# A change to a kernel

A Trainium2 kernel in raw Bass. Each change is traced through the code before it is run; then its result is given, and at the end why.

## The inputs

From the reference program:

~~~python
D_MODEL = 1024
BATCH = 1
SEQ = 1024
DEPTH = 1
DEC_BATCH = 8
DEC_SEQ = 4
PAST_LEN = 8192
PAGE_SIZE = 128
D_CONV = D_MODEL // 2
D_POOL = D_MODEL - D_CONV
D_MIX = D_CONV + D_POOL
CONV_WIDTH = 31
CONV_CTX = CONV_WIDTH - 1
CONV_HEADS = 8
POOL_WINDOWS = (2, 4, 8, 16)
N_POOL_GROUPS = len(POOL_WINDOWS)
POOL_GROUP = D_POOL // N_POOL_GROUPS
POOL_CTX = max(POOL_WINDOWS) - 1
N_MEM = 256
X_HEADS = 4
X_HEAD_DIM = D_MODEL // X_HEADS
D_FF = 4 * D_MODEL
LN_EPS = 1e-5
DN_ALPHA = (2.0 * DEPTH) ** 0.25
DN_BETA = (8.0 * DEPTH) ** -0.25
kernel_name = "hybrid_conv_pool_xattn_decoder_step"
_drawn_inputs = setup_inputs
def setup_inputs(seed: int = 0) -> dict:
    key = jax.random.key(seed)
    ks = iter(jax.random.split(key, 40))
    nrm = lambda shape, scale: jax.random.normal(next(ks), shape, jnp.float32) * scale
    d_in = 2 * D_CONV + D_POOL
    return {
        "x_prompt": nrm((BATCH, SEQ, D_MODEL), 1.0),
        "x_sample": nrm((DEC_BATCH, DEC_SEQ, D_MODEL), 1.0),
        "mem_prompt": nrm((BATCH, N_MEM, D_MODEL), 1.0),
        "cache_mem_k": nrm((DEPTH, DEC_BATCH, N_MEM, X_HEADS, X_HEAD_DIM), 1.0),
        "cache_mem_v": nrm((DEPTH, DEC_BATCH, N_MEM, X_HEADS, X_HEAD_DIM), DN_BETA),
        "state_conv": nrm((DEPTH, DEC_BATCH, CONV_CTX, D_CONV), 0.5),
        "state_pool": nrm((DEPTH, DEC_BATCH, POOL_CTX, D_POOL), 1.0),
        "w_in": nrm((DEPTH, D_MODEL, d_in), D_MODEL ** -0.5),
        "b_in": nrm((DEPTH, d_in), 0.02),
        "conv_w": nrm((DEPTH, CONV_WIDTH, D_CONV), CONV_WIDTH ** -0.5),
        "conv_b": nrm((DEPTH, D_CONV), 0.02),
        "gn_g": 1.0 + nrm((DEPTH, D_CONV), 0.02),
        "gn_b": nrm((DEPTH, D_CONV), 0.02),
        "pool_w": nrm((DEPTH, N_POOL_GROUPS, POOL_GROUP, POOL_GROUP), POOL_GROUP ** -0.5),
        "pool_scale": 1.0 + nrm((DEPTH, D_POOL), 0.1),
        "w_out": nrm((DEPTH, D_MIX, D_MODEL), D_MIX ** -0.5 * DN_BETA),
        "ln1_g": 1.0 + nrm((DEPTH, D_MODEL), 0.02),
        "ln1_b": nrm((DEPTH, D_MODEL), 0.02),
        "xq_w": nrm((DEPTH, D_MODEL, D_MODEL), D_MODEL ** -0.5),
        "xk_w": nrm((DEPTH, D_MODEL, D_MODEL), D_MODEL ** -0.5),
        "xv_w": nrm((DEPTH, D_MODEL, D_MODEL), D_MODEL ** -0.5 * DN_BETA),
        "xo_w": nrm((DEPTH, D_MODEL, D_MODEL), D_MODEL ** -0.5 * DN_BETA),
        "ln2_g": 1.0 + nrm((DEPTH, D_MODEL), 0.02),
        "ln2_b": nrm((DEPTH, D_MODEL), 0.02),
        "w1": nrm((DEPTH, D_MODEL, D_FF), D_MODEL ** -0.5),
        "b1": nrm((DEPTH, D_FF), 0.02),
        "w2": nrm((DEPTH, D_FF, D_MODEL), D_FF ** -0.5 * DN_BETA),
        "b2": nrm((DEPTH, D_MODEL), 0.02),
        "ln3_g": 1.0 + nrm((DEPTH, D_MODEL), 0.02),
        "ln3_b": nrm((DEPTH, D_MODEL), 0.02),
    }
def setup_inputs(seed=0):
    import zlib
    import numpy as np
    out = dict(_drawn_inputs(seed))
    spreads = {}
    factors = {'b_in': 2.689,
     'conv_b': 6.293,
     'gn_g': 21.4,
     'gn_b': 22.128,
     'ln1_g': 2.729,
     'ln1_b': 2.741,
     'ln2_g': 2.706,
     'ln2_b': 2.747,
     'b1': 4.62,
     'b2': 18.826,
     'ln3_g': 7.581,
     'ln3_b': 8.015,
     'pool_scale': 3.84}
    for name, (base, spread) in spreads.items():
        noise = np.random.default_rng([zlib.crc32(name.encode()), seed]).standard_normal(out[name].shape)
        drawn = base * np.exp(spread * noise) if base else spread * noise
        out[name] = __import__('jax').numpy.asarray(drawn.astype(out[name].dtype))
    for name, factor in factors.items():
        out[name] = (out[name] * factor).astype(out[name].dtype)
    return out
~~~

## The kernel

This version passes the check below. Parts that the changes do not touch are left out, as marked.

~~~python
from contextlib import ExitStack
import concourse.bass as bass
from concourse import mybir
P = 128
D = 1024
NB = D // P
TP = 1024
SB, ST = 8, 4
TS = SB * ST
T = TP + TS
D_CONV = 512
CB = D_CONV // P
# ... lines 13 to 16 left out
PCTX = 15
NMEM = 256
HEADS = 4
FF = 4096
FFG = 4
GB = FF // P // FFG
ALPHA = 2.0 ** 0.25
SCALE = 256.0 ** -0.5
EPS = 1e-5
CHUNKS = ((0, 384), (384, 768), (768, 1056))
TILES = tuple(128 * t for t in range(8)) + (T - P,)
NT = len(TILES)
PIECES = [(slice(k, k + 2), *CHUNKS[0]) for k in range(0, NB, 2)]
PIECES += [(slice(k, k + 4), *c) for c in CHUNKS[1:] for k in range(0, NB, 4)]
SLAB = NB * P
EXT = TP + CTX
DEXT = ST + CTX
PEXT = TP + PCTX
DPEXT = ST + PCTX
# ... lines 36 to 43 left out
for _name, _n in (("conv_w", CB * TAPS), ("b_in", 12), ("conv_b", 4), ("gn_g", 4), ("gn_b", 4), ("pool_scale", 4),
                  ("ln1_g", 8), ("ln1_b", 8), ("ln2_g", 8), ("ln2_b", 8), ("ln3_g", 8), ("ln3_b", 8),
                  ("b1", 32), ("b2", 8), ("ramp", 4 * 16), ("eps", 1), ("half", 62)):
# ... lines 47 to 51 left out
SIX = {b: 1 for b in range(6)}
LN_MEAN = {6: 2, 7: 1}
ROWS = (NB, NB, NB - 1)
SUMMED = (0, 7, 14, 20)
E2_LAST = (("E2L", 2), ("E2L", 5), ("E2M", 0), ("E2M", 3), ("E2L", 2), ("E2L", 5), ("E2N", 7), ("E2M", 3))
def times(n, banks):
    return {b: n * k for b, k in banks.items()}
LINEAR = (times(4, SIX), (2, 5))
SCORE, TURNED, VALUES, DSCORE, DTURNED, DPICK = (6, 7, 0), (1, 4), (2, 5), 3, 5, 2
BY_CHUNK = {2: 0}
UP = FF // P
S_ST = S_FF + UP
# ... lines 64 to 66 left out
VU = (UP - NB) // 2
# ... lines 68 to 74 left out
HT = T // 2
FORMS = ("11", "s2", "s1", "s3", "s4", "12", "22")
FORM_HIGHS = (0, 2, 5, 6, 3, 1, 4)
KEPT = UP - NB
# ... lines 79 to 87 left out
def mapped(banks):
    return {ATT_BANKS[b]: n for b, n in banks.items()}
ONE_BANK = ({0: 4, 3: 4}, (0, 3))
HALVES = (times(4, {0: 1, 1: 1, 3: 1, 4: 1}), ())
MEAN_AT = ((6, 7, 4, 5), (3, 6, 7, 4), (4, 5, 6, 7))
RSTD_AT = ((4, 5, 6, 7), (4, 5, 6, 7), (1, 2, 6, 7))
ONE_EACH = [{b: 1 for b in at} for at in (*MEAN_AT, *RSTD_AT)]
E1_STAGE = ("E1", "E1B", "E1C", "E1D")
STAGES = [("IN", times(6, SIX), (2, 5)), ("K", *ONE_BANK), ("V", {0: 1, 1: 1, 3: 1, 4: 1}, (3, 4)),
          ("PM", {b: 3 for b in POOL_BANKS}, ()), ("E1", SIX, (5,)), ("GM", {6: 1}, ()),
          ("M0", ONE_EACH[0], ()), ("M1", ONE_EACH[1], ()), ("M2", ONE_EACH[2], ()), ("E1B", SIX, (5,)), ("GV", {6: 1}, ()),
          ("R0", ONE_EACH[3], ()), ("E1C", SIX, (5,)), ("R1", ONE_EACH[4], ()), ("E1D", SIX, (5,)), ("R2", ONE_EACH[5], ()),
          ("E2", *HALVES), ("E2L", {2: 2, 5: 2}, (5,)), ("C1", LN_MEAN, ()), ("T1", SIX, ()),
          ("E2M", {0: 1, 3: 2}, (3,)), ("E2N", {7: 1}, ()),
          ("XQ", *LINEAR), ("ATT", {6: 6, 7: 5, 0: 5, 1: 8, 4: 8, 2: 8, 5: 8}, ()), ("DS", {DSCORE: 1}, (DSCORE,)),
          ("C2", {6: 1, 7: 1}, ()), ("DEC", {DTURNED: 1, DPICK: 1, 6: 2, 7: 2}, tuple(range(8))),
# ... lines 104 to 110 stand in the diff
    FREED[_name], FILLED[_name] = dict(_n), dict(_f)
    for _b, _k in _uses.items():
        _n[_b] += _k
        _f[_b] += 0 if _b in _silent else _k
def decoder_step(nc, hidden, xT, memT, slabs, pool_w, params, consts, conv_state, pool_state, dec_kv,
                 yT, kT, v_out, conv_p, conv_s, pool_p, pool_s):
    f32, f32r = mybir.dt.float32, mybir.dt.float32r
    ALU = mybir.AluOpType
    ACT = mybir.ActivationFunctionType
    AX = mybir.AxisListType.X
    ctx = ExitStack()
    BASE = 16512
    O_XH = BASE
# ... lines 124 to 126 left out
    O_KV = O_W + 6 * SLAB * 4
# ... lines 128 to 156 left out
    dkv = at("dec_kv", [P, 3, ST, 512], f32, O_XH)
# ... lines 158 to 164 left out
    gsel = at("gn_select", [P, 6, P // 2], f32, O_S + 2048)
    parts = [s[:, k, 0:TP] for k in range(2)] + [at("tap_part", [P, TP], f32, O_KV + 2 * T * 4)[:]]
    sums = at("window_sums", [P, 2, T], f32, O_KV)
    acc = at("ffn_sum", [P, NB, T], f32, O_KV)
    relu = at("relu", [P, 2, T], f32, O_KV + NB * T * 4)
    s3 = at("ln3_scratch", [P, 4, T], f32, O_XH)
# ... lines 171 to 199 left out
    inv128, inv_d, ident = con[:, 0:P], con[:, P:2 * P], con[:, 2 * P:3 * P]
    def col(name, i=0, n=1):
        c = COLS[name] + i
        return par[:, c:c + n] if isinstance(c, int) else par[:, bass.ds(c, n)]
    banks = ctx.enter_context(nc.psum_tensor("bank", [P, 8, 512], f32))
    ps = [banks[:, b, :] for b in range(8)]
    conv_sum = banks[:, 6:8, :].rearrange("p b n -> p (b n)")
    sems = {}
    def sem(name):
        if name not in sems:
            sems[name] = ctx.enter_context(nc.semaphore(name))
        return sems[name]
    full = [sem(f"bank_full{b}") for b in range(8)]
    free = [sem(f"bank_free{b}") for b in range(8)]
    split_done, used = sem("split_done"), sem("slab_used")
    class Own:
        def __init__(self, eng, name):
            self.eng, self.sem, self.n = eng, sem(name), 0
        def done(self, ins):
            ins.then_inc(self.sem, 1)
            self.n += 1
            return self.n
        def wait(self, n=None):
            self.eng.wait_ge(self.sem, self.n if n is None else n)
        def link(self, ins):
            self.done(ins)
            self.wait()
# ... lines 227 to 235 left out
    def over_blocks(ap, n=NB):
        return ap.unsqueeze(1).broadcast_to([P, n, ap.shape[-1]])
    def slab_arrived(eng, stage, n, p, c, i, last=2):
# ... lines 239 to 241 left out
        else:
            eng.wait_ge(full[b], FILLED[stage][b] + i + 1)
# ... lines 244 to 286 left out
    def _(sp):
# ... lines 288 to 345 left out
        sp.wait_ge(full[VALUES[1]], FILLED["ATT"][VALUES[1]] + 8)
# ... lines 347 to 351 left out
        def hidden_out(j):
# ... lines 353 to 355 left out
            sp.dma_start(hidden[:, UP + j, :], block_high(j).bitcast(f32)).then_inc(sem(f"hidden_out{p}"), 16)
# ... lines 357 to 434 left out
    def _(pool):
        high_done = sem("high_done")
        own = Own(pool, "pool_own")
        one = ones[:].broadcast_to([P, SLAB])
        pool.memset(ones[:], 1.0).then_inc(sem("one_set"), 1)
        pool.wait_ge(sem("one_set"), 1)
        def split(n, p, turn, own=0, slots=(wh, wl), freed=None, at=None):
# ... lines 442 to 483 left out
        def gated(i):
# ... lines 485 to 489 left out
            pool.tensor_tensor(qf[:, i, CTX + a:EXT], s[:, 3, a:TP], s[:, 2, a:TP], ALU.mult).then_inc(sem("u_done"), 1)
            pool.tensor_tensor(conv_dec(i)[:, :, CTX:DEXT], by_request(s[:, 3, TP:T]), by_request(s[:, 2, TP:T]),
                               ALU.mult).then_inc(sem("u_done"), 1)
# ... lines 493 to 498 left out
        def widen(g, w):
# ... lines 500 to 505 left out
            if w == 1:
                pool.sem_inc(sem("tokens_read"), 1)
        def sample_products(i):
# ... lines 509 to 519 left out
            own.wait()
            pool.sem_inc(sem("sample_products"), 1)
        def window_mean(g):
# ... lines 523 to 534 left out
            pool.sem_inc(sem("delta_done"), 1)
# ... lines 536 to 538 left out
        def tap_add(products, out, part):
            pool.wait_ge(sem("tap_product_k_full"), products)
            own.done(pool.tensor_tensor(parts[out], parts[out], parts[part], ALU.add))
            own.wait()
            pool.sem_inc(sem("tap_added"), 1)
# ... lines 544 to 550 left out
        for g, wn in enumerate(WINDOWS):
            pool.tensor_scalar(col("pool_scale", g), col("pool_scale", g), 1.0 / wn, None, ALU.mult).then_inc(sem("scale_set"), 1)
# ... lines 553 to 609 left out
        pool.tensor_scalar(minus128[:], inv128, -1.0, None, ALU.mult).then_inc(sem("minus_set"), 1)
        def out_split_low(n):
            slot = n % 2
            pool.wait_ge(sem("out_w_high"), n - S_E2)
            pool.sem_inc(high_done, 1)
# ... lines 615 to 621 left out
        def squares_added(c, lo, hi):
            a, z = CHUNKS[c]
            for j in range(lo, hi):
                pool.wait_ge(sem("row_squared"), NB * c + j + 1)
                if j > 1:
                    pool.wait_ge(sem("row_added"), SUMMED[c] + j - 1)
                pool.tensor_tensor(s[:, 1, a:z], s[:, 1, a:z], squares[:, j % 4, a:z], ALU.add).then_inc(sem("row_added"), 1)
# ... lines 629 to 644 left out
        pool.sem_inc(high_done, 1)
# ... lines 646 to 649 left out
        pool.sem_inc(high_done, 1)
# ... lines 651 to 655 left out
        for c, (a, z) in enumerate(CHUNKS):
            if c < 2:
                pool.wait_ge(full[3 + c], FILLED["XQ"][3 + c] + 4)
            else:
                pool.wait_ge(used, S_XQ + 8)
            for b in range(2):
                ins = pool.tensor_tensor(xf[:, b, a:z], xh[:, b, a:z].bitcast(f32), xl[:, b, a:z].bitcast(f32), ALU.add)
                ins.then_inc(sem("x_restored") if c == 2 else sem("x_piece_restored"), 1)
# ... lines 664 to 669 left out
        for h in range(HEADS):
            part = [q[:, 2 * h:2 * h + 2, j, TP:T].bitcast(f32).rearrange("p f (n t) -> p f n t", n=SB) for j in range(2)]
            pool.tensor_tensor(qz[:, 2 * h:2 * h + 2, :, h * ST:(h + 1) * ST], part[0], part[1], ALU.add)\
# ... lines 673 to 676 left out
        for b in VALUES:
            pool.wait_ge(full[b], FILLED["ATT"][b] + 8)
# ... lines 679 to 697 left out
        def ff_low(j):
            pool.wait_ge(sem("out_w_high"), N_BY_ACT + j + 1)
            pool.sem_inc(high_done, 1)
# ... lines 701 to 710 left out
        pool.sem_inc(high_done, 2)
# ... lines 712 to 745 left out
                    form_low(G, 4 + i // 3)
        for j in range(2):
            pool.wait_ge(sem("late_w_high"), j + 1)
            pool.tensor_tensor(wl[:, j, :], raw[:, j, :], wh[:, j, :].bitcast(f32), ALU.subtract).then_inc(split_done, 1)
        for j in range(2, NB):
            pool.wait_ge(sem("late_w_high"), j + 1)
            pool.tensor_tensor(late_low[:, j - 2, :], raw[:, j % 2, :], late_high[:, j - 2, :].bitcast(f32), ALU.subtract)\
                .then_inc(split_done, 1)
        for c, (a, z) in enumerate(CHUNKS):
            for j in range(1, ROWS[c]):
                pool.wait_ge(sem("row_squared"), 24 + (NB * c + j + 1))
                if j > 1:
                    pool.wait_ge(sem("row_added"), 20 + (SUMMED[c] + j - 1))
# ... lines 759 to 764 stand in the diff
        for i, j in enumerate(BY_POOL):
            pool.wait_ge(sem("tail_centred"), i + 1)
            pool.tensor_tensor(acc[:, j, a:z], acc[:, j, a:z], s3[:, 0, a:z], ALU.mult).then_inc(sem("tail_scaled"), 1)
    @block.tensor
    def _(pe):
        def take(b, n):
            if not (isinstance(n, int) and n == 0):
                pe.wait_ge(free[b], n)
        def product(out, w_high, w_low, x_high, x_low, first, last):
            pe.matmul(out, w_high, x_high, start=first, stop=False)
            pe.matmul(out, w_high, x_low, start=False, stop=False)
            return pe.matmul(out, w_low, x_high, start=False, stop=last)
        def slab_chunk(stage, p, c, i, parts, a, z, ready, signal, slots=(wh, wl), slot=None):
            b = 3 * p + c
            slot = p if slot is None else slot
            take(b, FREED[stage][b] + i)
            for k in range(NB):
                if ready:
                    ready(c, k)
                w = slice(k * P, (k + 1) * P)
# ... lines 785 to 820 left out
        with pe.Fori(0, 4) as i:
            for p in range(2):
                pe.wait_ge(sem("split_half"), 2 * i + p + 1)
                take(3 * p, FREED["K"][3 * p] + i)
                for k in range(NB):
                    if k == 4:
                        pe.wait_ge(split_done, S_K + 2 * i + p + 1)
                    w = slice(k * P, (k + 1) * P)
                    last = product(ps[3 * p][:, 0:NMEM], wh[:, p, w], wl[:, p, w], mem[:, 0, k], mem[:, 1, k], k == 0, k == 7)
                last.then_inc(used, 1)
        def pool_map(g):
# ... lines 832 to 834 left out
            for c, (a, z) in enumerate(CHUNKS):
                turn, b = divmod(3 * g + c, 4)
                b = POOL_BANKS[b]
                take(b, FREED["PM"][b] + turn)
# ... lines 839 to 844 left out
        for i in range(2):
            for n in range(4):
                p = n % 2
                pe.wait_ge(sem("split_half"), S_V - S_K + 4 * i + n + 1)
                for mt in range(2):
                    b = 3 * mt + i
                    if n == 0:
                        take(b, FREED["V"][b])
                    if mt == 1 and i == 1:
                        pool_map(n)
                    m = slice(mt * P, (mt + 1) * P)
                    for k in range(2):
                        if mt == 0 and k == 1:
                            pe.wait_ge(split_done, S_V + 4 * i + n + 1)
                        w = slice(k * 512, (k + 1) * 512)
# ... lines 860 to 898 left out
        def gn_spread(stage, c, at_banks, row):
# ... lines 900 to 902 left out
            for i, b in enumerate(at_banks):
                rows = slice(32 * i, 32 * i + 32)
                pe.matmul(ps[b][:, 0:z - a], gsel[rows, 2 * c:2 * c + 2, :], s[rows, row, 0:z - a], start=True, stop=True,
                          tile_position=(32 * i, 0)).then_inc(full[b], 1)
# ... lines 907 to 914 left out
        pe.wait_ge(sem("gn_select"), CB)
# ... lines 916 to 935 left out
        def ln_stats(n, c):
# ... lines 937 to 942 left out
            elif n == 1:
                pe.wait_ge(sem("row_summed"), SUMMED[c + 1])
                pe.wait_ge(sem("row_joined"), NB * (c + 1))
# ... lines 946 to 956 left out
            elif n == 1:
                pe.wait_ge(sem("row_squared"), NB * (c + 1))
                pe.wait_ge(sem("row_added"), SUMMED[c + 1])
# ... lines 960 to 1179 left out
        for j, c in W1_ORDER:
# ... lines 1181 to 1183 left out
            slab_chunk("W1", p, c, j // 2, x_parts, *CHUNKS[c], x_normed(2) if j == 0 else None, used if c == 2 else full[3 * p + c],
# ... lines 1185 to 1187 left out
        def up_product(f):
# ... lines 1189 to 1193 left out
            if f < 4:
                for n in (2 * k, 2 * k + 1):
                    take(n, FREED["UP"][n])
# ... lines 1197 to 1203 left out
            for c in range(2):
                t = slice(c * HT // 2, (c + 1) * HT // 2)
                for kb in range(4):
                    w = slice(kb * P, (kb + 1) * P)
# ... lines 1208 to 1213 left out
        pairs("W1B", S_FF + 4, 0, 2, x_parts)
        def unit_product(U, i):
# ... lines 1216 to 1220 left out
            if f < 4:
                for n in (2 * k, 2 * k + 1):
                    take(n, FREED["ST"][n])
            else:
                pe.wait_ge(sem("st_added"), f - 3)
            for c in range(2):
                out = ps[2 * k + c][:, 0:HT // 2]
                t = slice(c * HT // 2, (c + 1) * HT // 2)
                for kb in range(2):
                    w = slice(kb * P, (kb + 1) * P)
# ... lines 1231 to 1239 left out
        def down_chunk(j, c):
# ... lines 1241 to 1247 left out
            take(b, FREED["W2"][b] + j // 2)
            for k in range(NB):
                if j == 0:
                    hidden_ready(c, k)
                w = slice(k * P, (k + 1) * P)
                last = product(ps[b][:, 0:z - a], high[:, slot, w], low[:, slot, w], *q_parts(k, a, z), k == 0, k == NB - 1)
            last.then_inc(used if c == 2 else full[b], 1)
        def pivot_3(c):
# ... lines 1256 to 1258 left out
            if c:
                pe.wait_ge(sem("row_summed"), 20 + (SUMMED[c]))
            take(b, FREED["C3"][b] + c // 2)
            pe.matmul(ps[b][:, 0:z - a], inv128, acc[:, 0, a:z], start=True, stop=True).then_inc(full[b], 1)
        def stats_3(c):
            a, z = CHUNKS[c]
            mean, var = ps[c][:, 0:z - a], ps[3 + c][:, 0:z - a]
            take(c, FREED["T3"][c])
            whole = c < 2
            pe.wait_ge(sem("row_summed"), 20 + (SUMMED[c + 1]))
            means = pe.matmul(mean, inv_d, s3[:, 0, a:z], start=True, stop=whole)
            pe.wait_ge(sem("row_added"), 20 + (SUMMED[c + 1]))
            take(3 + c, FREED["T3"][3 + c])
            variances = pe.matmul(var, inv_d, s3[:, 1, a:z], start=True, stop=whole)
            pe.wait_ge(sem("row_joined"), 24 + (NB * (c + 1)))
            if not whole:
                means = pe.matmul(mean, inv_d, acc[:, NB - 1, a:z], start=False, stop=True)
            means.then_inc(full[c], 1)
            pe.wait_ge(sem("row_squared"), 24 + (NB * (c + 1)))
# ... lines 1278 to 1283 stand in the diff
                if j == 1:
# ... lines 1285 to 1291 stand in the diff
        def first_high(p):
            act.wait_ge(sem(f"raw_in{p}"), 16)
            act.copy(wh[:, p, :], raw[:, p, :]).then_inc(sem("in_w_high"), 1)
        first_high(0)
        for i, (f, a, z) in enumerate(PIECES):
            if i == 4:
                first_high(1)
            act.wait_ge(sem(f"x_in{i}"), 16)
            act.copy(xh[:, f, a:z], xf[:, f, a:z]).then_inc(sem("x_high"), 1)
        act.wait_ge(sem("mem_in"), 16)
        act.copy(mem[:, 0], memf[:, 1]).then_inc(sem("mem_high"), 1)
        act.wait_ge(sem("const_in"), 32)
        def in_high(n):
            p = n % 2
            act.wait_ge(sem(f"raw_in{p}"), 16 * (n // 2 + 1))
            act.wait_ge(used, n - 1)
            act.copy(wh[:, p, :], raw[:, p, :]).then_inc(sem("in_w_high"), 1)
        def gate_part(i, n, j, func, bias):
            p = n % 2
            for c, (a, z) in enumerate(CHUNKS):
                b = slab_arrived(act, "IN", n, p, c, n // 2)
                act.activation(s[:, j, a:z], ps[b][:, 0:z - a], func, bias=col("b_in", bias)).then_inc(free[b], 1)
# ... lines 1314 to 1319 left out
        def conv_outputs(i):
# ... lines 1321 to 1323 left out
            act.dma_start(conv_s[:, i], conv_dec(i)[:, :, ST:DEXT]).then_inc(sem(f"conv_out{i}"), 16)
        def pool_inputs(g):
            n = POOLED[g]
            p, turn = n % 2, n // 2
            for c, (a, z) in enumerate(CHUNKS):
                b = slab_arrived(act, "IN", n, p, c, turn)
                zp = min(z, TP)
                ins = act.activation(qf[:, CB + g, PCTX + a:PCTX + zp], ps[b][:, 0:zp - a], ACT.Identity,
                                     bias=col("b_in", 2 * CB + g))
                if z > TP:
                    own.done(ins)
                    ins = act.activation(pool_dec(g)[:, :, PCTX:DPEXT], by_request(ps[b][:, zp - a:z - a]),
                                         ACT.Identity, bias=col("b_in", 2 * CB + g))
                ins.then_inc(free[b], 1)
                if z > TP:
                    own.wait()
                    act.wait_ge(free[b], FREED["IN"][b] + turn + 1)
        def pool_outputs(g):
# ... lines 1342 to 1347 left out
            act.dma_start(pool_s[:, g], pool_dec(g)[:, :, ST:DPEXT]).then_inc(sem(f"pool_out{g}"), 16)
# ... lines 1349 to 1352 left out
        def slab_high(n):
# ... lines 1354 to 1357 left out
            for a in range(2):
                act.copy(halves(wh, p)[:, a], raw_slots[k][:, a]).then_inc(sem("mem_w_high"), 1)
        def tap_product(i, n, part):
            act.activation(parts[part], qf[:, i, APART[i][n]:APART[i][n] + TP], ACT.Copy,
                           scale=col("conv_w", TAPS * i + APART[i][n])).then_inc(sem("tap_product_k_full"), 1)
# ... lines 1363 to 1407 left out
        for j in range(NB):
            slab_high(S_K + 2 + j)
            b = slab_arrived(act, "K", S_K + j, j % 2, 0, j // 2, last=0)
            act.copy(kf[:, j, :], ps[b][:, 0:NMEM]).then_inc(sem("tap_product_k_full"), 1)
            act.copy(kh[:, j, :], ps[b][:, 0:NMEM]).then_inc(free[b], 1)
# ... lines 1413 to 1416 left out
        def pool_high(g):
            turn, b = divmod(3 * g + 2, 4)
            b = POOL_BANKS[b]
            act.wait_ge(full[b], FILLED["PM"][b] + turn + 1)
            for c, (a, z) in enumerate(CHUNKS):
                turn, b = divmod(3 * g + c, 4)
                b = POOL_BANKS[b]
                act.wait_ge(full[b], FILLED["PM"][b] + turn + 1)
                act.activation(q[:, CB + g, 0, a:z], ps[b][:, 0:z - a], ACT.Copy, scale=col("pool_scale", g))\
                    .then_inc(sem("mix_high"), 1)
        def v_part(i):
            act.wait_ge(used, S_V + 4 * (i + 1))
            act.wait_ge(full[i], FILLED["V"][i] + 1)
            w = slice(i * 512, (i + 1) * 512)
            for mt in range(2):
                b = 3 * mt + i
                ins = act.copy(vf[:, mt, w], ps[b][:])
                if i == 0:
                    ins.then_inc(free[b], 1)
                else:
                    ins.then_inc(sem("v_full"), 1)
                    act.copy(vh[:, mt, w], ps[b][:]).then_inc(free[b], 1)
# ... lines 1439 to 1449 left out
        for mt in range(2):
            act.copy(vh[:, mt, 0:512], vf[:, mt, 0:512]).then_inc(sem("v_full"), 1)
        act.wait_ge(sem("v_full"), 4)
        act.dma_start(v_out, vf[:]).then_inc(sem("v_out"), 16)
        for i in range(CB):
            rows = slice(32 * i, 32 * i + 32)
            act.copy(gsel[rows], ident[rows, 32 * i:32 * i + 6].unsqueeze(2).broadcast_to([32, 6, P // 2])).then_inc(sem("gn_select"), 1)
        row = slice(0, CHUNKS[0][1])
        act.wait_ge(full[6], FILLED["GM"][6] + 1)
        act.copy(s[:, 1, row], ps[6][:, row]).then_inc(free[6], 1)
        act.wait_ge(free[6], FREED["GM"][6] + 1)
        act.sem_inc(sem("gn_mean"), 1)
        for c, (a, z) in enumerate(CHUNKS):
            for i, b in enumerate(MEAN_AT[c]):
                act.wait_ge(free[b], FREED[f"M{c}"][b] + 1)
                act.activation(qf[:, i, T + a:T + z], qf[:, i, a:z], ACT.Square).then_inc(sem("gn_sq"), 1)
        act.wait_ge(full[6], FILLED["GV"][6] + 1)
        act.activation(s[:, 0, row], ps[6][:, row], ACT.Sqrt, bias=col("eps")).then_inc(free[6], 1)
        def gn_outputs(c):
            a, z = CHUNKS[c]
            for i in range(CB + 1):
# ... lines 1471 to 1475 left out
                if i:
                    act.wait_ge(sem("gn_out"), CB * c + i)
                    act.copy(q[:, i - 1, 0, a:z], qf[:, i - 1, T + a:T + z]).then_inc(sem("mix_high"), 1)
        def out_high_half(n):
# ... lines 1480 to 1487 left out
            act.copy(high, raw[:, slot, :]).then_inc(sem("out_w_high"), 1)
# ... lines 1489 to 1493 left out
        def ln_1():
            def first(c):
# ... lines 1496 to 1499 left out
                act.copy(first_round[:, a:z], xf[:, 0, a:z]).then_inc(sem("first_round"), 1)
            def square(c, lo, hi):
                a, z = CHUNKS[c]
                for j in range(lo, hi):
                    act.wait_ge(sem("row_joined"), NB * c + j + 1)
                    if j > 4:
                        act.wait_ge(sem("row_added"), SUMMED[c] + j - 4)
                    act.activation(squares[:, j % 4, a:z] if j else s[:, 1, a:z], xf[:, j, a:z], ACT.Square)\
                        .then_inc(sem("row_squared"), 1)
            mean_square, std, affine = ln_parts(1, s)
# ... lines 1510 to 1535 left out
        def ln_parts(n, scr, x=xf):
            def mean_square(c):
                a, z = CHUNKS[c]
                act.wait_ge(full[c], FILLED[f"T{n}"][c] + 1)
                act.activation(scr[:, 0, a:z], ps[c][:, 0:z - a], ACT.Square).then_inc(sem("ln_mean_sq"), 1)
            def std(c):
                a, z = CHUNKS[c]
                act.wait_ge(sem("ln_var"), 3 * (n - 1) + c + 1)
                y = ps[3 + c][:, 0:z - a]
                act.activation(y, y, ACT.Sqrt, bias=col("eps")).then_inc(sem("ln_std"), 1)
            def affine(c, half):
                a, z = CHUNKS[c]
                for j in range(4 * half, 4 * half + 5):
                    if j < 4 * half + 4:
                        if j % 2 == 0:
                            act.wait_ge(sem("ln_scaled"), 4 * c + 12 * (n - 1) + j // 2 + 1)
                        act.activation(x[:, j, a:z], x[:, j, a:z], ACT.Identity, scale=col(f"ln{n}_g", j),
                                       bias=col(f"ln{n}_b", j)).then_inc(sem("x_norm"), 1)
                    if j > 4 * half and n < 3:
                        act.wait_ge(sem("x_norm"), NB * (3 * (n - 1) + c) + j)
                        act.copy(xh[:, j - 1, a:z], xf[:, j - 1, a:z]).then_inc(sem("x_norm_high"), 1)
# ... lines 1557 to 1566 left out
        def ln_chunks(n, scr):
            mean_square, std, affine = ln_parts(n, scr)
# ... lines 1569 to 1574 left out
            def late_square(k):
# ... lines 1576 to 1581 left out
                act.activation(out, xf[:, SECOND[k], a:z], ACT.Square).then_inc(sem("ln_sq_late"), 1)
            def ff_high(j):
# ... lines 1584 to 1586 left out
                act.copy(keep_high[:, 2 + j, :] if j < 2 else wh[:, p, :], raw[:, p, :]).then_inc(sem("out_w_high"), 1)
# ... lines 1588 to 1639 left out
        def prob_t_high(i, hh):
            for t in range(2):
                b = TURNED[t]
                act.wait_ge(full[b], FILLED["ATT"][b] + 2 * i + hh + 1)
                if i:
                    act.wait_ge(full[VALUES[1]], FILLED["ATT"][VALUES[1]] + 2 * i + hh - 1)
                act.copy(pth[:, hh, :, t * P:(t + 1) * P], ps[b][:].rearrange("p (j n) -> p j n", j=4))\
                    .then_inc(sem("prob_t_high"), 1)
        def o_high(i, hh):
            for j in range(2):
                b = VALUES[j]
                act.wait_ge(full[b], FILLED["ATT"][b] + 2 * i + hh + 1)
# ... lines 1652 to 1672 left out
        for g in range(2):
            y = ps[DSCORE][:, g * NMEM:(g + 1) * NMEM]
            act.activation(y, y, ACT.Exp, bias=small[:, 48 + g:49 + g], accum_out=small[:, 50 + g:51 + g]).then_inc(sem("dec_exp"), 1)
        def dec_prob_t():
            act.wait_ge(sem("dec_pt_full"), 1)
            act.copy(dpt[:].rearrange("p m n -> p (m n)"), ps[DTURNED][:]).then_inc(free[DTURNED], 1)
        def dec_out(g, half):
# ... lines 1680 to 1682 left out
            act.copy(dout[:, half * 512:(half + 1) * 512], ps[6 + half][:]).then_inc(free[6 + half], 1)
        def pivot_kept(stage, c, b):
            a, z = CHUNKS[c]
            act.wait_ge(full[b], FILLED[stage][b] + 1)
            act.copy(s[:, 2, a:z], ps[b][:, 0:z - a]).then_inc(free[b], 1)
        def square_12(j):
# ... lines 1689 to 1692 left out
            act.activation(s[:, 3 if j else 1, 0:z], xf[:, j, 0:z], ACT.Square).then_inc(sem("ln_sq"), 1)
# ... lines 1694 to 1706 left out
        act.copy(q[:, :, 0, TP:T], ps[DPICK][:, 0:NMEM].rearrange("p (f n) -> p f n", n=TS)).then_inc(sem("o_high"), 1)
# ... lines 1708 to 1710 left out
        def form_high(G, *which):
            for i in which:
# ... lines 1713 to 1716 left out
                act.copy(forms_high[G % 2][:, i], forms_full[G % 2][:, i]).then_inc(sem("form_high"), 1)
        def w_form_high(U, i):
# ... lines 1719 to 1727 left out
            act.copy(wh_forms[:, f % 8, :], weight_source(U, i)).then_inc(sem("w_form_high"), 1)
        def up_high_out(j, squares_before):
            act.wait_ge(sem("square"), squares_before)
            act.copy(block_high(j), relu[:, j % 2, :]).then_inc(sem("unit_high"), 1)
# ... lines 1732 to 1735 left out
        def sum_begin(*blocks):
            for j in blocks:
                act.activation(acc[:, j, :], xh[:, j, :].bitcast(f32), ACT.Identity, scale=ALPHA, bias=col("b2", j)).then_inc(sem("sum_begun"), 1)
        def x_high(k):
            act.wait_ge(sem("form_sums"), k + 1)
            act.copy(xs_high[:, k], xs_full[:, k]).then_inc(sem("form_high"), 1)
        def up_high(f):
# ... lines 1743 to 1752 left out
            act.copy(wh_up[:, f % 4, :], up_source(V, i)).then_inc(sem("w_form_high"), 1)
        def up_copy(V):
# ... lines 1755 to 1757 left out
            act.copy(by_banks(up_part[:, 0, :]), pair(7 * V)).then_inc(sem("up_read"), 1)
        def up_relu(V, q, n, p, a):
# ... lines 1760 to 1763 left out
            act.activation(by_banks(y), pair(7 * V + q), ACT.Relu, bias=col("b1", 2 * V + p)).then_inc(sem("up_read"), 1)
            act.wait_ge(sem("up_read"), 5 * V + UP_READ[q])
            act.activation(y, y, ACT.Square).then_inc(sem("square"), 1)
# ... lines 1767 to 1822 left out
        def late_w_high(j):
# ... lines 1824 to 1826 left out
            if j < 2:
                act.copy(wh[:, j, :], raw[:, j, :]).then_inc(sem("late_w_high"), 1)
# ... lines 1829 to 1831 left out
            act.copy(late_high[:, j - 2, :], raw[:, j % 2, :]).then_inc(sem("late_w_high"), 1)
        def square_3(c, lo, hi):
            a, z = CHUNKS[c]
            for j in range(lo, hi):
                act.wait_ge(sem("row_joined"), 24 + (NB * c + j + 1))
                if j >= 3:
                    act.wait_ge(sem("row_added"), 20 + (SUMMED[c] + j - 2))
                act.activation(s3[:, 2 + j % 2 if j else 1, a:z], acc[:, j, a:z], ACT.Square).then_inc(sem("row_squared"), 1)
        mean_square, std, affine = ln_parts(3, s3, acc)
        late_w_high(0)
        late_w_high(1)
        late_w_high(2)
        late_w_high(3)
        late_w_high(4)
        for j in range(3):
            square_3(0, j, j + 1)
            late_w_high(5 + j)
        square_3(0, 3, NB)
        for c in (1, 2):
            square_3(c, 0, 3)
# ... lines 1852 to 1870 stand in the diff
            else:
                act.wait_ge(sem("ln_scaled"), 32 + j // 2 + 1)
            act.activation(acc[:, j, a:z], acc[:, j, a:z], ACT.Identity, scale=col("ln3_g", j), bias=col("ln3_b", j))\
                .then_inc(sem("y_by_act"), 1)
    @block.vector
    def _(dve):
        own = Own(dve, "dve_own")
        stt, tt, ts = dve.scalar_tensor_tensor, dve.tensor_tensor, dve.tensor_scalar
        def first_low(p):
            dve.wait_ge(sem("in_w_high"), p + 1)
            tt(wl[:, p, :], raw[:, p, :], wh[:, p, :].bitcast(f32), ALU.subtract).then_inc(split_done, 1)
        first_low(0)
        for i, (f, a, z) in enumerate(PIECES):
# ... lines 1884 to 1891 left out
        def tap(i, k):
            u, w = qf[:, i, k:k + TP], col("conv_w", TAPS * i + k)
            if k == 0:
                dve.wait_ge(sem("u_done"), 2 * (i + 1))
                return ts(conv_sum, u, w, col("conv_b", i), ALU.mult, ALU.add)
            out = qf[:, i, 0:TP] if k == TAPS - 1 else conv_sum
            return stt(out, u, w, conv_sum, ALU.mult, ALU.add)
        def sample_conv(i):
# ... lines 1900 to 1902 left out
            for h in range(2):
                ins = dve.tensor_reduce(out[:, 2 * h:2 * h + 2], sample_part(i, h), AX, ALU.add)
                if h == 0:
                    own.done(ins)
                else:
                    ins.then_inc(sem("conv_kept"), 1)
            own.wait()
# ... lines 1910 to 1919 left out
        def mix_low(g):
            for c, (a, z) in enumerate(CHUNKS):
                b = POOL_BANKS[(3 * g + c) % 4]
                dve.wait_ge(sem("mix_high"), 3 * g + c + 1)
                stt(q[:, CB + g, 1, a:z], ps[b][:, 0:z - a], col("pool_scale", g), q[:, CB + g, 0, a:z].bitcast(f32),
                    ALU.mult, ALU.subtract).then_inc(free[b], 1)
# ... lines 1926 to 1929 left out
            dve.sem_inc(sem("mix_low"), 1)
        def e1_join(j, *chunks):
            dve.wait_ge(sem("x_restored"), j + 1)
            for c in chunks:
# ... lines 1934 to 1937 left out
                else:
                    dve.wait_ge(full[b], FILLED[E1_STAGE[j // 2]][b] + 1)
                stt(xf[:, j, a:z], xf[:, j, a:z], ALPHA, ps[b][:, 0:z - a], ALU.mult, ALU.add).then_inc(free[b], 1)
        for i in range(CB - 1):
            conv(i)
        def gn_centre(c):
            a, z = CHUNKS[c]
            for i, b in enumerate(MEAN_AT[c]):
                dve.wait_ge(full[b], FILLED[f"M{c}"][b] + 1)
                tt(qf[:, i, a:z], qf[:, i, a:z], ps[b][:, 0:z - a], ALU.subtract).then_inc(free[b], 1)
        def gn_scale(c):
            a, z = CHUNKS[c]
            for i, b in enumerate(RSTD_AT[c]):
                dve.wait_ge(full[b], FILLED[f"R{c}"][b] + 1)
                dve.wait_ge(free[MEAN_AT[c][i]], FREED[f"M{c}"][MEAN_AT[c][i]] + 1)
                tt(qf[:, i, a:z], qf[:, i, a:z], ps[b][:, 0:z - a], ALU.mult).then_inc(free[b], 1)
# ... lines 1954 to 1975 left out
        row = slice(0, CHUNKS[0][1])
        dve.wait_ge(free[6], FREED["GV"][6] + 1)
        dve.reciprocal(s[:, 0, row], s[:, 0, row]).then_inc(sem("gn_rstd"), 1)
# ... lines 1979 to 1992 left out
        def norm_parts(n, scr, x=xf):
            i0 = 3 * (n - 1)
            def variance(c):
                a, z = CHUNKS[c]
                dve.wait_ge(full[3 + c], FILLED[f"T{n}"][3 + c] + 1)
                dve.wait_ge(sem("ln_mean_sq"), i0 + c + 1)
                if n == 2 and c == 2:
                    dve.wait_ge(sem("ln_d_late"), NB)
                elif n == 1:
                    dve.wait_ge(sem("row_joined"), NB * (c + 1))
                elif n == 3:
                    dve.wait_ge(sem("row_joined"), 24 + (NB * (c + 1)))
                else:
                    dve.wait_ge(sem("ln_d7"), BY_CHUNK[n] + c + 1)
                y = ps[3 + c][:, 0:z - a]
                tt(y, y, scr[:, 0, a:z], ALU.subtract).then_inc(sem("ln_var"), 1)
            def centre(c, h):
                a, z = CHUNKS[c]
                dve.wait_ge(full[c], FILLED[f"T{n}"][c] + 1)
                x4 = x[:, 4 * h:4 * h + 4, a:z]
                ins = tt(x4, x4, over_blocks(ps[c][:, 0:z - a], 4), ALU.subtract)
                if h == 0:
                    own.done(ins)
                else:
                    ins.then_inc(free[c], 1)
                    dve.wait_ge(free[c], FREED[f"T{n}"][c] + 1)
            def invert(c):
                a, z = CHUNKS[c]
                dve.wait_ge(sem("ln_std"), i0 + c + 1)
                own.link(dve.reciprocal(ps[3 + c][:, 0:z - a], ps[3 + c][:, 0:z - a]))
            def scale(c, h):
                a, z = CHUNKS[c]
                for j in (4 * h, 4 * h + 2):
                    x2 = x[:, j:j + 2, a:z]
                    tt(x2, x2, over_blocks(ps[3 + c][:, 0:z - a], 2), ALU.mult).then_inc(sem("ln_scaled"), 1)
                if h == 1:
                    dve.wait_ge(sem("ln_scaled"), 12 * (n - 1) + 4 * (c + 1))
                    dve.sem_inc(free[3 + c], 1)
# ... lines 2031 to 2041 left out
        def ln_last(n, scr, join, late):
# ... lines 2043 to 2049 left out
            variance, centre, invert, scale = norm_parts(n, scr)
# ... lines 2051 to 2085 left out
        def ln_1():
            variance, centre, invert, scale = norm_parts(1, s)
            def join(j, c):
# ... lines 2089 to 2095 left out
                else:
                    dve.wait_ge(full[b], FILLED[stage][b] + turn + 1)
                tt(xf[:, j, a:z], xf[:, j, a:z], ps[b][:, 0:z - a], ALU.add).then_inc(free[b], 1)
                dve.wait_ge(free[b], FREED[stage][b] + turn + 1)
                if j:
                    dve.sem_inc(sem("row_joined"), 1)
            def shift_first(c):
                a, z = CHUNKS[c]
                b = 6 + c % 2
                dve.wait_ge(full[b], FILLED["C1"][b] + c // 2 + 1)
                tt(xf[:, 0, a:z], xf[:, 0, a:z], ps[b][:, 0:z - a], ALU.add).then_inc(sem("row_joined"), 1)
            def add(j, c):
                a, z = CHUNKS[c]
                y = ps[6 + c % 2][:, 0:z - a]
                dve.wait_ge(sem("row_joined"), NB * c + j + 1)
                if j > 1:
                    dve.wait_ge(sem("row_summed"), SUMMED[c] + j - 1)
                tt(y if j < ROWS[c] - 1 else s[:, 0, a:z], y if j > 1 else xf[:, 0, a:z], xf[:, j, a:z], ALU.add)\
                    .then_inc(sem("row_summed"), 1)
                if j == ROWS[c] - 1:
                    dve.wait_ge(sem("row_summed"), SUMMED[c + 1])
                    dve.sem_inc(free[6 + c % 2], 1)
# ... lines 2118 to 2199 left out
        def normalise(t):
            for j in range(2):
# ... lines 2202 to 2205 left out
                for i in range(2):
                    h = 2 * j + i
                    ins = ts(prob[:, t % 2, h * NMEM:(h + 1) * NMEM], ps[b][:, i * NMEM:(i + 1) * NMEM],
# ... lines 2209 to 2262 left out
        for g in range(2):
            ins = ts(dprob[:, g, :], ps[DSCORE][:, g * NMEM:(g + 1) * NMEM], small[:, 52 + g:53 + g], None, ALU.mult)
# ... lines 2265 to 2271 left out
        def xo_join(j, c):
# ... lines 2273 to 2278 left out
            else:
                dve.wait_ge(full[b], FILLED["XO1"][b] + j // 2)
            stt(xf[:, j, a:z], xf[:, j, a:z], ALPHA, ps[b][:, 0:z - a], ALU.mult, ALU.add).then_inc(free[b], 1)
# ... lines 2282 to 2295 left out
        def join_late(k):
# ... lines 2297 to 2299 left out
            stt(xf[:, j, a:z], xf[:, j, a:z], ALPHA, ps[b][:, 0:z - a], ALU.mult, ALU.add).then_inc(free[b], 1)
            dve.wait_ge(free[b], FREED["XO2"][b] + k // 4 + 1)
            if k == 0:
                dve.sem_inc(sem("ln_y_late"), 1)
# ... lines 2304 to 2315 left out
        for j in range(NB - 2):
# ... lines 2317 to 2320 left out
            if j == 0:
                dve.sem_inc(sem("ln_y"), 1)
# ... lines 2323 to 2331 left out
        dve.sem_inc(sem("o_low"), 1)
# ... lines 2333 to 2378 left out
        def join(u, i):
            first, sixth, seventh = sums_1[:, u, :], sums_6[:, u, :], sums_7[:, u, :]
            c11, c12 = acc[:, u, 0:HT], acc[:, 4 + u, 0:HT]
            dve.wait_ge(sem("st_added"), 7 * (NU - UNITS + u) + min(i + 1, 2))
            if i == 0:
                tt(c11, c11, first, ALU.add).then_inc(sem("sums_joined"), 1)
            elif i == 1:
                tt(sixth, sixth, first, ALU.add).then_inc(sem("sums_joined"), 1)
# ... lines 2387 to 2441 left out
        def sum_set(j):
            dve.wait_ge(sem("sum_begun"), j + 1)
            ins = stt(acc[:, j, :], xl[:, j, :].bitcast(f32), ALPHA, acc[:, j, :], ALU.mult, ALU.add)
            if j >= UNITS:
                own.link(ins)
                ins = tt(acc[:, j, 0:HT], acc[:, j, 0:HT], acc[:, j, HT:T], ALU.subtract)
            ins.then_inc(sem("acc_set"), 1)
# ... lines 2449 to 2503 left out
        variance, centre, invert, scale = norm_parts(3, s3, acc)
        def block_3(c, j):
# ... lines 2506 to 2509 left out
            b = slab_arrived(dve, "W2", LATE + j, j % 2, c, j // 2)
            tt(acc[:, j, a:z], acc[:, j, a:z], ps[b][:, 0:z - a], ALU.add).then_inc(free[b], 1)
            dve.wait_ge(free[b], FREED["W2"][b] + j // 2 + 1)
            if j == 0:
                dve.sem_inc(sem("ln3_first"), 1)
                return
            if j == 1:
                dve.wait_ge(full[6 + c % 2], FILLED["C3"][6 + c % 2] + c // 2 + 1)
            for i in ((0, 1) if j == 1 else (j,)):
                tt(acc[:, i, a:z], acc[:, i, a:z], pivot, ALU.subtract).then_inc(sem("row_joined"), 1)
            dve.wait_ge(sem("row_joined"), 24 + (NB * c + j + 1))
            if j < ROWS[c]:
                if j > 1:
                    dve.wait_ge(sem("row_summed"), 20 + (SUMMED[c] + j - 1))
                tt(total if j < ROWS[c] - 1 else s3[:, 0, a:z], total if j > 1 else acc[:, 0, a:z], acc[:, j, a:z], ALU.add)\
                    .then_inc(sem("row_summed"), 1)
            if j == NB - 1:
                dve.wait_ge(sem("row_summed"), 20 + (SUMMED[c + 1]))
                dve.sem_inc(free[6 + c % 2], 1)
# ... lines 2529 to 2534 left out
        for c in (1, 2):
            blocks_3(c, 0, 3)
            variance(c - 1)
            centre(c - 1, 0)
            blocks_3(c, 3, 4)
            invert(c - 1)
            blocks_3(c, 4, 5)
            scale(c - 1, 0)
            blocks_3(c, 5, 6)
            centre(c - 1, 1)
            blocks_3(c, 6, 7)
            if c == 1:
                scale(c - 1, 1)
            blocks_3(c, 7, NB)
# ... lines 2549 to 2563 stand in the diff
    ctx.close()
def kernel(x_prompt, x_sample, mem_prompt, cache_mem_k, cache_mem_v, state_conv, state_pool,
           w_in, b_in, conv_w, conv_b, gn_g, gn_b, pool_w, pool_scale, w_out,
           ln1_g, ln1_b, xq_w, xk_w, xv_w, xo_w, ln2_g, ln2_b, w1, b1, w2, b2, ln3_g, ln3_b):
    import numpy as np
    import concourse.bacc as bacc
    from concourse import mybir as mb
    from concourse.bass_utils import run_bass_kernel_spmd as run
    def feature_major(a):
        a = np.asarray(a)
        return a.reshape(a.shape[0], -1, P).transpose(2, 1, 0)
    def blocks(w, k=NB):
        w = np.asarray(w)
        return w.reshape(k, P, -1, P).transpose(2, 1, 0, 3).reshape(-1, P, k * P)
# ... lines 2578 to 2587 left out
    halves = up[:UP - NB].reshape(VU, 2, P, 2, SLAB // 2).transpose(0, 3, 2, 1, 4).reshape(2 * VU, P, SLAB)
    ff = [up[UP - NB:UP - NB + 4], halves, up[UP - NB + 4:], quarters, blocks(down[GROUPS * 4 * P:])]
# ... lines 2590 to 2621 left out
    args["hidden"] = nc.dram_tensor("hidden", (P, UP + NB, T), mb.dt.float32, kind="Internal").ap()
# ... lines 2623 to 2632 left out
    return (y[:TP].reshape(1, TP, D), y[TP:].reshape(SB, ST, D), k, v, cp, cs, pp, pss)
~~~

## The check

Each version is built for the chip and then run in the instruction-level simulator with its race detector on. The run must end, and the outputs must be finite and agree with the reference within bounds. A version can fail by a data race, a semaphore race, a deadlock, NaN or inf, wrong values, a read of memory that it has not written, or a refusal by the build. The simulator fills memory that was never written with NaN and refuses most reads of bytes that still belong to an earlier tile.

## Change 1, to the kernel above

~~~diff
--- before.py
+++ after.py
@@ -104,7 +104,7 @@
           ("XO0", {0: 1, 1: 1, 3: 1, 4: 1}, (1, 4)), ("XO1", {0: 3, 1: 3, 3: 3, 4: 3}, ()), ("C2L", {2: 1}, ()),
           ("XO2", {b: 2 for b in LATE_BANKS}, LATE_BANKS),
           ("T2", SIX, ())]
-STAGES += [("W1", times(2, SIX), (2, 5)), ("UP", {}, ()), ("W1B", times(2, SIX), (2, 5)), ("ST", {}, ()), ("W2", *LINEAR), ("C3", LN_MEAN, ()), ("T3", SIX, ())]
+STAGES += [("W1", times(2, SIX), (2, 5)), ("UP", {}, ()), ("W1B", times(2, SIX), (2, 5)), ("ST", {}, ()), ("W2", *LINEAR), ("C3", LN_MEAN, ()), ("T3", SIX, ()), ("S3", {3: 1}, ())]
 FREED, FILLED = {}, {}
 _n, _f = {b: 0 for b in range(8)}, {b: 0 for b in range(8)}
 for _name, _uses, _silent in STAGES:
@@ -759,6 +759,7 @@
                 pool.tensor_tensor(s3[:, 1, a:z], s3[:, 1, a:z], s3[:, 2 + j % 2, a:z], ALU.add).then_inc(sem("row_added"), 1)
         a, z = CHUNKS[2]
         pool.wait_ge(sem("tail_mean"), 1)
+        pool.wait_ge(full[5], FILLED["T3"][5] + 1)
         for j in BY_POOL:
             pool.tensor_tensor(acc[:, j, a:z], acc[:, j, a:z], s3[:, 2, a:z], ALU.subtract).then_inc(sem("tail_centred"), 1)
         pool.wait_ge(sem("tail_rstd"), 1)
@@ -1278,6 +1279,32 @@
             if not whole:
                 variances = pe.matmul(var, inv_d, s3[:, 3, a:z], start=False, stop=True)
             variances.then_inc(full[3 + c], 1)
+        def stats_last():
+            a, z = CHUNKS[2]
+            q = (z - a) // 4
+            take(2, FREED["T3"][2])
+            pe.wait_ge(sem("row_summed"), 20 + SUMMED[3])
+            pe.matmul(ps[2][:, 0:z - a], inv_d, s3[:, 0, a:z], start=True, stop=False)
+            pe.wait_ge(sem("row_joined"), 24 + NB * 3)
+            pe.matmul(ps[2][:, 0:z - a], inv_d, acc[:, NB - 1, a:z], start=False, stop=True).then_inc(full[2], 1)
+            take(5, FREED["T3"][5])
+            pe.wait_ge(sem("row_added"), 20 + SUMMED[3])
+            for o, first, last in ((0, s3[:, 0], acc[:, NB - 1]), (q, s3[:, 1], s3[:, 3])):
+                if o:
+                    pe.wait_ge(sem("row_squared"), 24 + NB * 3)
+                for rows, start in ((first, True), (last, False)):
+                    for i in range(4):
+                        ins = pe.matmul(ps[5][32 * i:32 * i + 32, o:o + q], inv_d[:, 0:32], rows[:, a + q * i:a + q * (i + 1)],
+                                        start=start, stop=not start, tile_position=(0, 32 * i))
+            ins.then_inc(full[5], 1)
+            take(3, FREED["S3"][3])
+            pe.wait_ge(sem("gn_select"), 2 * CB)
+            pe.wait_ge(sem("tail_inverted"), 1)
+            for i in range(4):
+                rows = slice(32 * i, 32 * i + 32)
+                ins = pe.matmul(ps[3][:, q * i:q * (i + 1)], s3[rows, 3, 0:P], s3[rows, 0, a + 2 * q:a + 3 * q], start=True, stop=True,
+                                tile_position=(32 * i, 0))
+            ins.then_inc(full[3], 1)
         for c in range(3):
             for j in range(NB):
                 down_chunk(j, c)
@@ -1285,7 +1312,7 @@
                     pivot_3(c)
                     if c:
                         stats_3(c - 1)
-        stats_3(2)
+        stats_last()
     @block.scalar
     def _(act):
         own = Own(act, "act_own")
@@ -1852,19 +1879,28 @@
             mean_square(c - 1)
             std(c - 1)
             square_3(c, 3, 6)
+            if c == 2:
+                act.wait_ge(sem("row_added"), 20 + SUMMED[1])
+                act.wait_ge(full[3], FILLED["T3"][3] + 1)
+                for i in range(4):
+                    rows = slice(32 * i, 32 * i + 32)
+                    act.copy(s3[rows, 3, 0:P], ident[rows, 32 * i:32 * i + 1].broadcast_to([32, P])).then_inc(sem("gn_select"), 1)
             affine(c - 1, 0)
             square_3(c, 6, NB)
             if c == 1:
                 affine(c - 1, 1)
         a, z = CHUNKS[2]
-        mean_square(2)
-        act.wait_ge(sem("row_added"), 20 + (SUMMED[3]))
+        w4 = (z - a) // 4
+        act.wait_ge(full[2], FILLED["T3"][2] + 1)
+        act.wait_ge(sem("row_added"), 20 + SUMMED[3])
         act.copy(s3[:, 2, a:z], ps[2][:, 0:z - a]).then_inc(sem("tail_mean"), 1)
-        std(2)
+        act.wait_ge(full[5], FILLED["T3"][5] + 1)
+        act.activation(s3[:, 0, a:a + w4], ps[5][:, 0:w4], ACT.Square).then_inc(sem("ln_mean_sq"), 1)
+        act.wait_ge(sem("ln_var"), 9)
+        act.activation(s3[:, 0, a + w4:a + 2 * w4], ps[5][:, w4:2 * w4], ACT.Sqrt, bias=col("eps")).then_inc(sem("ln_std"), 1)
         affine(1, 1)
-        act.wait_ge(sem("tail_inverted"), 1)
-        act.wait_ge(sem("ln_var"), 9)
-        act.copy(s3[:, 0, a:z], ps[5][:, 0:z - a]).then_inc(sem("tail_rstd"), 1)
+        act.wait_ge(full[3], FILLED["S3"][3] + 1)
+        act.copy(s3[:, 0, a:z], ps[3][:, 0:z - a]).then_inc(sem("tail_rstd"), 1)
         for j in BY_ACT:
             if j in BY_POOL:
                 act.wait_ge(sem("tail_scaled"), BY_POOL.index(j) + 1)
@@ -2549,15 +2585,20 @@
         scale(1, 1)
         a, z = CHUNKS[2]
         n = NB - len(BY_POOL)
-        variance(2)
+        w4, h = (z - a) // 4, n // 2
+        dve.wait_ge(full[5], FILLED["T3"][5] + 1)
+        dve.wait_ge(sem("ln_mean_sq"), 9)
+        tt(ps[5][:, w4:2 * w4], ps[5][:, w4:2 * w4], s3[:, 0, a:a + w4], ALU.subtract).then_inc(sem("ln_var"), 1)
         dve.wait_ge(sem("tail_mean"), 1)
-        own.done(tt(acc[:, 0:n, a:z], acc[:, 0:n, a:z], over_blocks(ps[2][:, 0:z - a], n), ALU.subtract))
-        invert(2)
-        dve.sem_inc(sem("tail_inverted"), 1)
-        dve.wait_ge(sem("tail_rstd"), 1)
+        own.done(tt(acc[:, 0:h, a:z], acc[:, 0:h, a:z], over_blocks(ps[2][:, 0:z - a], h), ALU.subtract))
+        dve.wait_ge(sem("ln_std"), 9)
+        dve.reciprocal(s3[:, 0, a + 2 * w4:a + 3 * w4], s3[:, 0, a + w4:a + 2 * w4]).then_inc(sem("tail_inverted"), 1)
+        own.done(tt(acc[:, h:n, a:z], acc[:, h:n, a:z], over_blocks(ps[2][:, 0:z - a], n - h), ALU.subtract))
+        own.wait()
+        dve.wait_ge(full[3], FILLED["S3"][3] + 1)
         for j in range(0, n, 2):
             x2 = acc[:, j:j + 2, a:z]
-            tt(x2, x2, over_blocks(ps[5][:, 0:z - a], 2), ALU.mult).then_inc(sem("ln_scaled"), 1)
+            tt(x2, x2, over_blocks(ps[3][:, 0:z - a], 2), ALU.mult).then_inc(sem("ln_scaled"), 1)
         for j in BY_DVE:
             dve.wait_ge(sem("ln_scaled"), 32 + j // 2 + 1)
             ts(acc[:, j, a:z], acc[:, j, a:z], col("ln3_g", j), col("ln3_b", j), ALU.mult, ALU.add).then_inc(sem("y_by_dve"), 1)
~~~

### Trace

1. The hunks in order.
- `STAGES` gains `("S3", {3: 1}, ())`: a further use of bank 3 after T3.
- Pool: a wait on `full[5]` before the `tail_centred` subtractions.
- PE: new `stats_last`, using banks 2, 5 and 3, `s3` rows 0, 1 and 3, `acc[:, 7]`, `gn_select` and `tail_inverted`.
- PE: `stats_3(2)` becomes `stats_last()`.
- ACT: four selector copies into `s3[rows, 3, 0:P]` at `c == 2`. Square and Sqrt go from bank 5 into `s3[:, 0]`, and the `tail_rstd` copy now reads bank 3.
- DVE: the variance is formed on `ps[5][:, w4:2*w4]`, the centring is split at `h`, the reciprocal goes to SBUF, and the scaling reads bank 3.

2. Numbers. `CHUNKS[2]` is (768, 1056), so the width is 288 and `q = w4 = 72`. In `s3[:, 0]` the mean square goes to columns 768:840, the root to 840:912 and the reciprocal to 912:984. `SUMMED[3]` is 20, so the row waits are at 40, and `row_joined` and `row_squared` at 48.

3. Counts. `FREED["S3"][3]` is `FREED["T3"][3] + 1`. That increment comes from `scale(0, 1)`, `dve.sem_inc(free[3 + c], 1)`, issued at `c == 1`, so `take(3, ...)` is met. `FILLED["S3"][3] + 1` is met by the new `ins.then_inc(full[3], 1)`. `gn_select` reaches 4 from the `gsel` copies and 8 with the new ones, equal to `2 * CB`. `ln_var`, `ln_mean_sq` and `ln_std` keep three increments per norm, so chunk 2 of norm 3 gives 9 in each, matching the old `3 * (n - 1) + c + 1`. No cycle appears: DVE variance, ACT Sqrt, DVE reciprocal, PE spread, ACT copy.

4. Accumulation in bank 5. With `o = 0`, four `start=True` matmuls write partitions 0:32, 32:64, 64:96 and 96:128, columns 0:72. The Trainium skill's page "PSUM — Partial Sum Buffer" states that a first matmul clears the written-bits only on the quadrants it writes. So tile `i` leaves the others' bits alone, and the four `start=False` matmuls add. With `o = 72`, the starts clear bits again but leave the finished data in columns 0:72. Quadrant `i` then holds the mean and the mean of squares of tokens `768 + 72i` onward. These are column tiles, all at row position 0, on disjoint partitions of the bank. The sums come out right.

5. The selector. Do the copies into `s3[rows, 3, 0:128]` meet an earlier user? Row 3, columns 0:384 held chunk 0's odd squares. Pool read them up to `row_added` 27, which is the new wait `20 + SUMMED[1]`. `stats_3(0)` has `whole` true and reads no row 3. Chunks 1 and 2 use columns from 384 upward. The source `ident[rows, 32i:32i+1]` is a constant loaded before `const_in`. The selector has row `32i` all ones and the rest zero, and PE reads it only after `gn_select` reaches 8. That closes it.

6. Writes over PE's inputs.
- The Square into `s3[:, 0, 768:840]` follows `act.wait_ge(full[5], ...)`. The skill's page on TensorE states that matmuls complete in program order, so the increment on the last bank-5 matmul covers every read of `s3[:, 0]`.
- Pool's subtraction on `acc[:, j]` may include block 7, which the mean pass reads again, and the new `full[5]` wait covers it.
- DVE's centring follows its own `full[5]` wait.
- The copy into `s3[:, 2, a:z]` keeps `row_added >= 40`.

7. Banks 2 and 5 across engines. ACT Square reads bank 5. The DVE subtract waits `ln_mean_sq >= 9`, and ACT Sqrt waits `ln_var >= 9`, so they run one at a time. DVE reads bank 2 after `tail_mean`, which ACT's copy raises on completion. The reciprocal waits `ln_std >= 9`. The final copy over `s3[:, 0, 768:1056]` waits `full[3]`, which lies behind `tail_inverted` and so behind every reader of those three column ranges. All ordered.

8. The spread into bank 3. Three of the four matmuls run as follows.
- `i = 0`: rows 0:32, `tile_position=(0, 0)`, output `ps[3][:, 0:72]`.
- `i = 1`: rows 32:64, position (32, 0), columns 72:144.
- `i = 3`: rows 96:128, position (96, 0), columns 216:288.

Each has `lhsT` of shape [32, 128], so each writes all 128 partitions of bank 3. Are two row tiles allowed in one bank at once? The PSUM page states that different row tiles may not access one bank at the same time, that software must synchronise them, and that this pairing raised the collision error when measured at four or more fp32 columns. Here there are 72. The loop holds no wait between the matmuls, and only the last carries `then_inc(full[3], 1)`. The TensorE page says that matmuls on distinct row groups run concurrently, a few nanoseconds apart. Program-order completion therefore does not separate them. By contrast, `gn_spread` sends each row tile to its own bank, `ps[b]` over `at_banks`. This is an unordered bank conflict among four PE writes, present on every schedule.

9. The readers of bank 3. ACT runs `act.wait_ge(full[3], FILLED["S3"][3] + 1)` and then copies `ps[3][:, 0:288]`. DVE runs `dve.wait_ge(full[3], FILLED["S3"][3] + 1)` and then multiplies by `ps[3][:, 0:288]`. The old code held DVE back with `dve.wait_ge(sem("tail_rstd"), 1)`, and the diff removes that line. No new wait links the two: `own.wait()` covers only DVE's own subtractions, and ACT waits on `ln_scaled` only after its copy. Both are released by the same increment and read the same bank on all four quadrants. The PSUM page counts a ScalarE read against a VectorE read on one bank and quadrant as a collision. This is a second bank conflict.

10. Remaining places. The tile positions match the start partitions: output `32i` for the column tiles, operands `32i` for the row tiles. Every DVE instruction has at most one PSUM tensor input, and Pool touches only SBUF. The selector broadcast has the form of the `gsel` copy. No new allocation is made. `BY_POOL` is defined in left-out lines, so `h` cannot be given, but the two slices cover `0:n` for any value. The spread values themselves would be correct: column `72i + t` receives the reciprocal from partition `32i`.

11. Weighing. The counts, the accumulation and the SBUF orderings close. Two PSUM bank conflicts remain, both on bank 3. The row-tiled writes of step 8 come first and occur on every schedule. The unordered ACT and DVE reads of step 9 follow, and rest on the removed `tail_rstd` wait. Either one is an access pair that nothing orders. The forecast is a data race, a PSUM bank conflict on bank 3, before any output is compared.

Verdict before the run: it fails with a data race (chance of passing: 10 in 100).

### Result

The version failed with a data race.

~~~text
PsumBankConflict: PSUM bank conflict (core 0): PE WRITE(bank) and the earlier PE WRITE(bank) both use PSUM bank 3, partitions 0-31, and nothing orders them: the earlier instruction is PE instruction #8765 and engine PE is only synchronized with PE instructions through #8764. PSUM collision: two Tensor Engine matmuls from different row tiles (stationary operands at SBUF partitions 0 and 32, tiling mode 32x128) write the same PSUM bank quadrant (partitions 0-127 and 0-127) without ordering. The PE array runs different row tiles of one tiling mode concurrently; on trn2 this is NRT error 1004 (PSUM_COLLISION) at 4 or more fp32 columns per matmul and silently wrong sums at 1-2 columns.
Prior Instruction I-11033 :  PE Matmult wait:S[tail_inverted]>=1 out=[dt.float32@bank_set+1536:[[4096, 128], [1, 72]]] in=[dt.float32@ln3_scratch_82_set+912:[[4224, 32], [1, 72]], dt.float32@ln3_scratch_82_set+3168:[[4224, 32], [1, 128]]] start_tensor_calc=True stop_tensor_calc=True tile_size=(32, 128) tile_position=(0, 0) 
Current Instruction I-11034 :  PE Matmult out=[dt.float32@bank_set+1608:[[4096, 128], [1, 72]]] in=[dt.float32@ln3_scratch_82_set+136080:[[4224, 32], [1, 72]], dt.float32@ln3_scratch_82_set+138336:[[4224, 32], [1, 128]]] start_tensor_calc=True stop_tensor_calc=True tile_size=(32, 128) tile_position=(32, 0) 
~~~

## Trying a fix

Step 8 already found this: instructions I-11033 and I-11034 are spread matmuls `i = 0` and `i = 1`, at stationary partitions 0 and 32, both in bank 3. A repair must order all four completions. Step 9's unordered ACT and DVE reads need the removed `tail_rstd` order too.

~~~diff
--- before.py
+++ after.py
@@ -1303,7 +1303,7 @@
             for i in range(4):
                 rows = slice(32 * i, 32 * i + 32)
-                ins = pe.matmul(ps[3][:, q * i:q * (i + 1)], s3[rows, 3, 0:P], s3[rows, 0, a + 2 * q:a + 3 * q], start=True, stop=True,
-                                tile_position=(32 * i, 0))
-            ins.then_inc(full[3], 1)
+                pe.matmul(ps[3][:, q * i:q * (i + 1)], s3[rows, 3, 0:P], s3[rows, 0, a + 2 * q:a + 3 * q], start=True, stop=True,
+                          tile_position=(32 * i, 0)).then_inc(full[3], 1)
+                pe.wait_ge(full[3], FILLED["S3"][3] + i + 1)
         for c in range(3):
             for j in range(NB):
@@ -1900,5 +1900,5 @@
         act.activation(s3[:, 0, a + w4:a + 2 * w4], ps[5][:, w4:2 * w4], ACT.Sqrt, bias=col("eps")).then_inc(sem("ln_std"), 1)
         affine(1, 1)
-        act.wait_ge(full[3], FILLED["S3"][3] + 1)
+        act.wait_ge(full[3], FILLED["S3"][3] + 4)
         act.copy(s3[:, 0, a:z], ps[3][:, 0:z - a]).then_inc(sem("tail_rstd"), 1)
         for j in BY_ACT:
@@ -2596,5 +2596,5 @@
         own.done(tt(acc[:, h:n, a:z], acc[:, h:n, a:z], over_blocks(ps[2][:, 0:z - a], n - h), ALU.subtract))
         own.wait()
-        dve.wait_ge(full[3], FILLED["S3"][3] + 1)
+        dve.wait_ge(sem("tail_rstd"), 1)
         for j in range(0, n, 2):
             x2 = acc[:, j:j + 2, a:z]
~~~

Each spread matmul now raises `full[3]`, and PE waits for that count before the next, so no two row tiles overlap. ACT waits for all four increments, and DVE reads bank 3 only after ACT's copy. No later stage uses the bank 3 count, and ACT's copy needs nothing that DVE issues after its wait. The remaining risk is a hidden fault in the tail, in left-out lines or in the bank 5 column tiles. Chance of passing: 86 in 100.

The patched version passed the check.

The pass confirms that the waits order both pairs; the hunks were not tried apart, and the patched version was not run on a chip. It cures the fault inside bank 3 and gives up the overlap of the four row tiles and of the ACT and DVE reads. "A repair must order all four completions" is false: one bank per row tile, as in `gn_spread`, would also do. Nor do the reads need the `tail_rstd` order in particular: a wait that puts DVE's reads before ACT's copy would also keep them apart.

## Why change 1 failed

The rule is that different row tiles of one tiling mode may not write one bank and quadrant at once, even in disjoint columns. It stands in the message and in the Trainium skill's page "PSUM — Partial Sum Buffer", which agree. Before the change, `stats_3(2)` used no row tiles.

For the reads, the same page forbids ScalarE and VectorE on one bank and quadrant together; the wait on `tail_rstd` kept them apart. That fault alone was not run.

A chip would be harmed: the page reports error 1004 from 4 fp32 columns, and these matmuls have 72.

The trace in hindsight. Step 8 decided it, and step 11 ranked it first.

One clause of step 9 is false: "ACT waits on `ln_scaled` only after its copy". `affine(1, 1)` runs before the copy and waits for `ln_scaled` at 31 and 32. Those come from `scale(1, 1)`, ahead of DVE's bank-3 reads, so the step's finding stands. The run of the change stopped before that pair, and the patched version orders it.

Step 3's three increments per norm rested partly on left-out callers. The patched version keeps the waits at 9 and the bank-5 column tiles of step 4, which settles both for the simulator only.

To carry over. When a change packs matmuls with different row positions in `tile_position`, list each one's output bank and quadrants: two of one tiling mode that write the same quadrant need separate banks, or a wait or an explicit drain between them, even on disjoint columns. When a wait between ScalarE and VectorE is removed, check whether both now read one PSUM bank behind the same increment.
